# A change to a kernel

A Trainium2 kernel in Tile for eight cores. Each change is traced through the code before it is run; then its result is given, and at the end why.

## The inputs

From the reference program:

~~~python
D_MODEL = 1024
BATCH = 1
SEQ = 512
DEPTH = 2
CHUNK = 64
N_MEM = 256
HEAD_DIM = 64
A_HEADS = 6
A_WIDTH = A_HEADS * HEAD_DIM
A_DECAY_LORA = 32
A_ICLR_LORA = 32
A_VRES_LORA = 32
A_GATE_LORA = 64
A_GN_EPS = 64e-5
A_PROJ = 3 * A_WIDTH + A_DECAY_LORA + A_ICLR_LORA + A_GATE_LORA
B_HEADS = 6
B_WIDTH = B_HEADS * HEAD_DIM
B_PREV_CHUNKS = 8
B_BAND = (B_PREV_CHUNKS + 1) * CHUNK
REL_MAX = 256
N_REL = CHUNK - 1 + REL_MAX + 1
C_GROUPS = 4
C_GROUP_DIM = 64
C_WIDTH = C_GROUPS * C_GROUP_DIM
POOL_WINDOWS = (2, 4, 8, 16)
MIX_WIDTH = A_WIDTH + B_WIDTH + C_WIDTH
IN_PROJ = A_PROJ + 3 * B_WIDTH + C_WIDTH
X_HEADS = 4
X_HEAD_DIM = D_MODEL // X_HEADS
D_FF = 2816
RMS_EPS = 1e-6
NEG_INF = -1e30
kernel_name = "hybrid_rwkv7_chunkattn_pool_macaron"
~~~

The reference program's inputs, by name, type and shape, before any split over the cores:

~~~text
x: bfloat16 [1, 512, 1024]
mem: bfloat16 [1, 256, 1024]
norm_ffn1: bfloat16 [2, 1024]
ffn1_wi: bfloat16 [2, 1024, 5632]
ffn1_wo: bfloat16 [2, 2816, 1024]
norm_mix: bfloat16 [2, 1024]
w_in: bfloat16 [2, 1024, 2688]
w_out: bfloat16 [2, 1024, 1024]
a_mu: bfloat16 [2, 1280]
a_w0: bfloat16 [2, 384]
a_w_up: bfloat16 [2, 32, 384]
a_a0: bfloat16 [2, 384]
a_a_up: bfloat16 [2, 32, 384]
a_g_up: bfloat16 [2, 64, 384]
a_k_k: bfloat16 [2, 384]
a_k_a: bfloat16 [2, 384]
a_r_k: bfloat16 [2, 6, 64]
a_gn_g: bfloat16 [2, 384]
a_gn_b: bfloat16 [2, 384]
a_v0: bfloat16 [1, 384]
a_v_down: bfloat16 [1, 384, 32]
a_v_up: bfloat16 [1, 32, 384]
b_q_gain: bfloat16 [2, 64]
b_k_gain: bfloat16 [2, 64]
b_rel_bias: bfloat16 [2, 6, 320]
c_pool_w: bfloat16 [2, 4, 64, 64]
c_pool_scale: bfloat16 [2, 256]
norm_cross: bfloat16 [2, 1024]
norm_mem: bfloat16 [2, 1024]
x_wq: bfloat16 [2, 1024, 1024]
x_wkv: bfloat16 [2, 1024, 2048]
x_wo: bfloat16 [2, 1024, 1024]
x_q_gain: bfloat16 [2, 256]
x_k_gain: bfloat16 [2, 256]
norm_ffn2: bfloat16 [2, 1024]
ffn2_wi: bfloat16 [2, 1024, 5632]
ffn2_wo: bfloat16 [2, 2816, 1024]
~~~

## The kernel

This version passes the check below. Parts that the changes do not touch are left out, as marked.

~~~python
import numpy as np
import ml_dtypes
import concourse.bass as bass
from concourse import mybir
from concourse.kernels.custom_comms import mesh
BF = mybir.dt.bfloat16
H = mybir.dt.float16
FR = mybir.dt.float32r
F32 = mybir.dt.float32
I32 = mybir.dt.int32
ALU = mybir.AluOpType
ACT = mybir.ActivationFunctionType
AX = mybir.AxisListType.X
G8 = [list(range(8))]
W8 = ("core_a", "core_b", "hbm")
L, D, T, DFF = 2, 1024, 512, 2816
HT = 256
FS = DFF // 8
FJ = [(0, 128), (128, 128), (256, 96)]
EPS = 1e-6
GN_EPS = 64e-5
EM = float(np.exp(-0.5))
# ... lines 23 to 38 left out
    same = (p // 64) == (f // 64)
# ... lines 40 to 58 left out
def _bands():
    i = np.arange(128)
    p, f = i[:, None], i[None, :]
    out = np.zeros((2, 128, 6, 128), np.float32)
    for c, wins in enumerate(((2, 4), (8, 16))):
        for g, win in enumerate(wins):
            inw = (p <= f) & (p > f - win)
            cnt = np.minimum(f + 1, win).astype(np.float32)
            out[c, :, 3 * g + 0] = inw / cnt - (p == f)
            out[c, :, 3 * g + 1] = inw / float(win) - (p == f)
            out[c, :, 3 * g + 2] = ((p - 128) > (f - win)) / float(win)
    return out.reshape(2, 128, 768).astype(np.float16)
def _relsel():
    x = np.arange(640)
    idx = np.clip(511 - x, -63, 256) + 63
    j = np.zeros((384, 640), np.float32)
    j[idx, x] = 1.0
    return j.astype(ml_dtypes.bfloat16)
def kernel(tc, ins, outs):
    nc = tc.nc
    V, S, G, PE, SY = nc.vector, nc.scalar, nc.gpsimd, nc.tensor, nc.sync
    pid = nc.s_assert_within(SY.snap(SY.partition_id()), 0, 7, skip_runtime_bounds_check_because='core index is in 0..7')
    s6 = nc.s_assert_within(SY.snap((pid + 2) >> 3), 0, 1, skip_runtime_bounds_check_because='core index is in 0..7')
    s7 = nc.s_assert_within(SY.snap((pid + 1) >> 3), 0, 1, skip_runtime_bounds_check_because='core index is in 0..7')
    hd = nc.s_assert_within(SY.snap(pid - s6 - s7), 0, 5, skip_runtime_bounds_check_because='core index is in 0..7')
# ... lines 84 to 87 left out
    bdram = nc.inline_tensor(_bands(), name="k_bands")
# ... lines 89 to 96 left out
    erev = nc.dram_tensor("k_erev", [L, 640], BF)
    import contextlib
    es = contextlib.ExitStack()
    with es:
# ... lines 101 to 106 left out
        w1 = es.enter_context(tc.sbuf_pool(name="w1", bufs=1))
# ... lines 108 to 110 left out
        def P(shape, dt, tag):
            return cp.tile(shape, dt, name=tag, tag=tag)
        ONE = set("mvg mvT mvd mdv nhd fsg oxb oot xsq xpr nst nhf nhl xqT nsq mk2 mt1 mav mkr".split())
        def W(shape, dt, tag):
            return (w1 if tag in ONE else wk).tile(shape, dt, name=tag, tag=tag)
        def W3(shape, tag):
            return w3.tile(shape, FR, name=tag, tag=tag)
        def RX(shape, tag, dt=H):
            return rx.tile(shape, dt, name=tag, tag="rx")
        def W1(shape, tag, dt=H, name=None):
            return w1.tile(shape, dt, name=name or tag, tag=tag)
        def ps(pool, shape, dt=F32, tag="t"):
            return pool.tile(shape, dt, name=f"ps_{tag}", tag=tag)
        def acc():
            return ps(pacc, [128, 512], F32, "acc")
        def sm(shape=(128, 512), dt=F32):
            t = ps(psm, [128, 512] if dt == F32 else [128, 1024], dt, "sm" if dt == F32 else "sm")
            return t
        def rw():
            return ps(prw, [128, 512], F32, "rw")
        NF = cn.index("tot") + 1
        con = P([128, (len(cn) - NF) * 128], BF, "con")
        conl = RX([128, NF * 128], "conl", BF)
        SY.dma_start(out=conl[:], in_=cdram[:, 0:NF * 128])
        SY.dma_start(out=con[:], in_=cdram[:, NF * 128:])
        conr = P([128, NF * 128], FR, "conr")
        V.tensor_copy(out=conr[:], in_=conl[:])
        CR = {n: conr[:, i * 128:(i + 1) * 128] for i, n in enumerate(cn[:NF])}
        C = {n: con[:, i * 128:(i + 1) * 128] for i, n in enumerate(cn[NF:])}
        ident = C["identb"]
        ones = C["onesb"]
        identR = CR["ident"]
        ident32 = identR.bitcast(F32)
        onesR = CR["ones"]
        istackR = CR["istack"][:, 0:64]
        identH = P([128, 128], H, "identH")
        V.tensor_copy(out=identH[:], in_=ident)
        identH = identH[:]
        xin = RX([128, 4, 128], "xin", BF)
        SY.dma_start(out=xin[:], in_=ins["x"][0].rearrange("(i p) f -> p i f", p=128))
        grow = P([24, 128], BF, "grow")
        for n, nm in enumerate(("norm_ffn1", "norm_mix", "norm_cross", "norm_ffn2")):
            SY.dma_start(out=grow[2 * n:2 * n + 2, :], in_=ins[nm][:, :])
        SY.dma_start(out=grow[8:24, :], in_=ins["norm_mem"].rearrange("l (k p) -> (l k) p", p=128))
        seln = P([128, 2], F32, "seln")
        SY.dma_start(out=seln[:], in_=sdram[bass.ds(pid, 1), :, :].rearrange("o p c -> (o p) c"))
        lscale = P([128, 1], F32, "lscale")
        SY.dma_start(out=lscale[:], in_=ldram[:, :])
        wt = {}
        pend = []
        def wtile(key, shape):
            nm = key[0].replace("ffn1", "ffn").replace("ffn2", "ffn")
            pool, tag = (wp, nm) if nm in ("ffn_wi", "ffn_wo") else \
                (cp, nm)
            wt[key] = pool.tile(shape, BF, name="w_" + "_".join(map(str, key)), tag="w_" + tag)
            return wt[key]
        def q(fn):
            pend.append(fn)
        def dma(out, in_):
            return SY.dma_start(out=out, in_=in_)
        def load_wi(l, nm):
            t = wtile((nm + "_wi", l), [128, 8, 2 * FS])
            src = ins[nm + "_wi"][l].rearrange("(k p) f -> p k f", p=128)
            for k in range(0, 8, 4):
                for c in (0, 1):
                    q(lambda k=k, c=c: dma(t[:, k:k + 4, c * FS:(c + 1) * FS],
                                           src[:, k:k + 4, bass.ds(pid * FS + c * DFF, FS)]))
        def load_wo(l, nm):
            t = wtile((nm + "_wo", l), [128, 8, 3, 128])
            src = ins[nm + "_wo"][l].rearrange("(r h) c -> h r c", h=FS)
            for j, (o, n) in enumerate(FJ):
                q(lambda j=j, o=o, n=n: dma(t[0:n, :, j, :], src[o:o + n]))
        def load_mix(l):
            t = wtile(("win", l), [128, 8, 512])
            src = ins["w_in"][l].rearrange("(k p) f -> p k f", p=128)
            cols = [(0, 64 * pid, 64), (64, 64 * pid + 384, 64),
                    (128, vcol + 768, 64), (192, 1152, 128),
                    (320, 64 * pid + 1280, 64), (384, 64 * pid + 1664, 64),
                    (448, acol + 2048, 64)]
            for o, c, n in cols:
                if isinstance(c, int):
                    q(lambda o=o, c=c, n=n: dma(t[:, :, o:o + n], src[:, :, c:c + n]))
                else:
                    q(lambda o=o, c=c, n=n: dma(t[:, :, o:o + n], src[:, :, bass.ds(c, n)]))
        def load_wout(l):
            t = wtile(("wout", l), [128, 8, 128])
            s = ins["w_out"][l]
            q(lambda: dma(t[0:64, 0:6, :], s[0:384].rearrange("(h p) c -> p h c", p=64)))
            q(lambda: dma(t[64:128, 0:6, :], s[384:768].rearrange("(h p) c -> p h c", p=64)))
            q(lambda: dma(t[:, 6:8, :], s[768:1024].rearrange("(h p) c -> p h c", p=128)))
        def load_kv(l):
            t = wtile(("xk", l), [128, 8, 256])
            src = ins["x_wkv"][l].rearrange("(k p) f -> p k f", p=128)
            q(lambda: dma(t[:], src[:, :, bass.ds((pid >> 1) * 256, 256)]))
            t2 = wtile(("xv", l), [128, 8, 128])
            q(lambda: dma(t2[:], src[:, :, bass.ds(pid * 128 + 1024, 128)]))
            t3 = wtile(("xo", l), [128, 8, 128])
            q(lambda: dma(t3[:], ins["x_wo"][l].rearrange("(k p) c -> p k c", p=128)))
        def load_q(l):
            t = wtile(("xq", l), [128, 8, 256])
            q(lambda: dma(t[:], ins["x_wq"][l].rearrange("(k p) c -> p k c", p=128)))
        def pump(n, inst=None):
            for _ in range(min(n, len(pend))):
                d = pend.pop(0)()
                if inst is not None:
                    tc.add_manual_dep(d.ins, inst.ins.name,
                                      mybir.DependencyInfo(mybir.DependencyClass.Sync, mybir.DependencyReason.DATA),
                                      reason="pace")
        load_wi(0, "ffn1")
        pump(4)
        load_wo(0, "ffn1")
        pump(3)
        NV = 320 + 128 + 6 * 64 + 128
        rows, upb, bib, pwb, rels = {}, {}, {}, {}, {}
        for l in range(L):
            r = RX([1, NV + 128 + 512], f"row{l}", BF)
            rows[l] = r
            def rowload(o, n, src):
                SY.dma_start(out=r[0:1, o:o + n], in_=src)
            mu = ins["a_mu"][l:l + 1]
            rowload(0, 64, mu[:, bass.ds(64 * pid, 64)])
            rowload(64, 64, mu[:, bass.ds(64 * pid + 384, 64)])
            rowload(128, 64, mu[:, bass.ds(64 * pid + 768, 64)])
            rowload(192, 128, mu[:, 1152:1280])
            o = 320
            for nm in ("a_w0", "a_a0", "a_k_k", "a_k_a"):
                rowload(o, 64, ins[nm][l:l + 1, bass.ds(64 * hd, 64)])
                o += 64
            rowload(o, 64, ins["a_r_k"].rearrange("l h d -> l (h d)")[l:l + 1, bass.ds(64 * hd, 64)])
            o += 64
            for nm in ("a_gn_g", "a_gn_b"):
                rowload(o, 64, ins[nm][l:l + 1, bass.ds(64 * hd, 64)])
                o += 64
            rowload(o, 64, ins["a_v0"][0:1, bass.ds(64 * hd, 64)])
            o += 64
            rowload(o, 64, ins["b_q_gain"][l:l + 1, :])
            rowload(o + 64, 64, ins["b_k_gain"][l:l + 1, :])
            o += 128
            rowload(o, 128, ins["c_pool_scale"][l:l + 1, bass.ds(128 * s7, 128)])
            o += 128
            rowload(o, 256, ins["x_q_gain"][l:l + 1, :])
            rowload(o + 256, 256, ins["x_k_gain"][l:l + 1, :])
            u = P([128, 192], BF, f"upb{l}")
            V.memset(u[:], 0.0)
            SY.dma_start(out=u[0:32, 0:64], in_=ins["a_w_up"][l, :, bass.ds(64 * hd, 64)])
            SY.dma_start(out=u[32:64, 64:128], in_=ins["a_a_up"][l, :, bass.ds(64 * hd, 64)])
            SY.dma_start(out=u[64:128, 128:192], in_=ins["a_g_up"][l, :, bass.ds(64 * hd, 64)])
            upb[l] = u
            pw = P([128, 128], BF, f"pw{l}")
            V.memset(pw[:], 0.0)
            SY.dma_start(out=pw[0:64, 0:64],
                         in_=ins["c_pool_w"][l, bass.ds(2 * s7, 1)].rearrange("o c d -> (o c) d"))
            SY.dma_start(out=pw[64:128, 64:128],
                         in_=ins["c_pool_w"][l, bass.ds(2 * s7 + 1, 1)].rearrange("o c d -> (o c) d"))
            pwb[l] = pw
            rc = P([3, 128], BF, f"relc{l}")
            V.memset(rc[:], 0.0)
            rb = ins["b_rel_bias"][l, bass.ds(hd, 1), :]
            SY.dma_start(out=rc[0:2, :], in_=rb[:, 0:256].rearrange("o (k p) -> (o k) p", p=128))
            SY.dma_start(out=rc[2:3, 0:64], in_=rb[:, 256:320])
            rels[l] = rc
        vdn = P([64, 32], BF, "vdn")
        SY.dma_start(out=vdn[:], in_=ins["a_v_down"][0, bass.ds(64 * hd, 64), :])
        vup = P([32, 64], BF, "vup")
        SY.dma_start(out=vup[:], in_=ins["a_v_up"][0, :, bass.ds(64 * hd, 64)])
        bands = P([128, 768], H, "bands")
        q(lambda: dma(bands[:], bdram[bass.ds(s7, 1), :, :].rearrange("o p c -> (o p) c")))
        relj = RX([128, 3, 640], "relj", BF)
        dma(relj[:], rdram.rearrange("(k p) c -> p k c", p=128))
        memin = W1([128, 2, 1024], "B4", BF, "memin")
        q(lambda: dma(memin[:], ins["mem"][0].rearrange("(t p) f -> p t f", p=128)))
        load_mix(0)
        load_kv(0)
        load_wout(0)
        load_q(0)
        load_wi(0, "ffn2")
        load_wo(0, "ffn2")
        load_wi(1, "ffn1")
        load_kv(1)
        load_wo(1, "ffn1")
        load_mix(1)
        load_wout(1)
        load_q(1)
        load_wi(1, "ffn2")
        load_wo(1, "ffn2")
        gps = sm(dt=BF)
        PE.transpose(gps[:, 0:24], grow[0:24, :], ident[0:24, 0:24])
        gcol = P([128, 24], F32, "gcol")
        V.tensor_copy(out=gcol[:], in_=gps[:, 0:24])
        xr = [P([128, HT], F32, f"xr{h}") for h in range(2)]
        for h in range(2):
            xp = sm(dt=BF)
            for t in range(2):
                PE.transpose(xp[:, t * 128:(t + 1) * 128], xin[:, 2 * h + t, :], ident)
            V.tensor_copy(out=xr[h][:], in_=xp[:, 0:HT])
        meaner = P([8, 2], FR, "meaner")
        V.tensor_scalar(out=meaner[:], in0=onesR[0:8, 0:2].bitcast(F32), scalar1=1.0 / D, scalar2=None, op0=ALU.mult)
        isel = P([128, 128], BF, "isel")
        V.tensor_scalar(out=isel[:], in0=ident, scalar1=seln[:, 0:1], scalar2=None, op0=ALU.mult)
        vb = {}
        def prep_params(l):
            r = rows[l]
            NR = NV + 640
            t = W1([128, NR], "A4", BF, "vbt")
            tk = P([128, 704], BF, f"vb{l}")
            o = 0
            while o < NR:
                n = min(512, NR - o)
                p = sm()
                PE.matmul(p[:, 0:n], lhsT=ones[0:1, :], rhs=r[0:1, o:o + n], start=True, stop=True)
                S.copy(out=t[:, o:o + n], in_=p[:, 0:n])
                o += n
            V.tensor_copy(out=tk[:, 0:320], in_=t[:, 0:320])
            V.tensor_copy(out=tk[:, 320:704], in_=t[:, 448:832])
            d = {"mu": tk[:, 0:320]}
            V.tensor_scalar(out=tk[:, 128:192], in0=t[:, 128:192], scalar1=seln[:, 0:1], scalar2=None, op0=ALU.mult)
            o = 448
            for nm in ("kk", "ka", "rk", "gng", "gnb", "v0"):
                d[nm] = tk[:, o - 128:o - 64]
                o += 64
            gk = P([128, 64], F32, f"gk{l}")
            V.scalar_tensor_tensor(out=gk[:], in0=t[:, o:o + 64], scalar=8.0, in1=t[:, o + 64:o + 128],
                                   op0=ALU.mult, op1=ALU.mult)
            d["gk"] = gk
            o += 128
            pwh = P([128, 128], H, f"pwh{l}")
            V.scalar_tensor_tensor(out=pwh[:], in0=pwb[l][:], scalar=seln[:, 1:2], in1=t[:, o:o + 128],
                                   op0=ALU.mult, op1=ALU.mult)
            pwb[l] = pwh
            o += 128
            gx = P([128, 256], F32, f"gx{l}")
            V.scalar_tensor_tensor(out=gx[:], in0=t[:, o:o + 256], scalar=16.0, in1=t[:, o + 256:o + 512],
                                   op0=ALU.mult, op1=ALU.mult)
            d["gx"] = gx
            hk = P([128, 64], BF, f"hk{l}")
            V.tensor_scalar(out=hk[:], in0=d["ka"], scalar1=0.5, scalar2=None, op0=ALU.mult)
            ok = P([128, 64], F32, f"ok{l}")
            V.tensor_scalar(out=ok[:], in0=d["ka"], scalar1=-0.5, scalar2=1.0, op0=ALU.mult, op1=ALU.add)
            d["hk"], d["ok"] = hk, ok
            b = P([128, 192], BF, f"bib{l}")
            V.memset(b[:], 0.0)
            V.tensor_copy(out=b[0:1, 0:128], in_=r[0:1, 320:448])
            V.tensor_scalar(out=upb[l][64:128, 128:192], in0=upb[l][64:128, 128:192], scalar1=0.5, scalar2=None,
                            op0=ALU.mult)
            V.tensor_copy(out=b[64:128, 128:192], in_=upb[l][64:128, 128:192])
            bib[l] = b
            rp = sm(dt=BF)
            PE.transpose(rp[:, 0:3], rels[l][:], ident[0:3, 0:3])
            rT = W([128, 4], BF, "relT")
            V.tensor_copy(out=rT[:, 0:3], in_=rp[:, 0:3])
            ev = W1([1, 640], "pm0", BF, "erv")
            for o, n in ((0, 320), (320, 320)):
                p = sm()
                for k in range(3):
                    PE.matmul(p[0:1, 0:n], lhsT=rT[:, k:k + 1], rhs=relj[:, k, o:o + n],
                              start=(k == 0), stop=(k == 2))
                V.tensor_copy(out=ev[0:1, o:o + n], in_=p[0:1, 0:n])
            SY.dma_start(out=erev[l:l + 1, :], in_=ev[:])
            ms = P([128, 512], BF, f"mst{l}")
            e0 = erev[l:l + 1, 0:512]
            hank = bass.AP(e0.tensor, e0.offset, [[1, 128], [1, 512]])
            SY.dma_start(out=ms[:], in_=hank)
            V.memset(ms[64:128, 448:512], -1e30)
            d["mst"] = ms
            vb[l] = d
        def exchange(out, in_, pat="R p f -> S p R f", stream=None, rearrange=False):
            f = mesh.tile_mesh_alltoall_device if rearrange else mesh.tile_mesh_allgather_device
            f(tc, out, in_, pat, replica_groups=G8, stream=stream)
        def rsq(x, n, tag, np_=128):
            y = wk.tile([np_, n], F32, name="rsqy", tag="rsqy" + tag)
            V.tensor_scalar(out=y[:].bitcast(I32), in0=x.bitcast(I32), scalar1=-0.5, scalar2=1597463007.0,
                            op0=ALU.mult, op1=ALU.add)
            t = wk.tile([np_, n], F32, name="rsqt", tag="rsqt" + tag)
            for it in range(2):
                V.tensor_tensor(out=t[:], in0=y[:], in1=y[:], op=ALU.mult)
                V.scalar_tensor_tensor(out=t[:], in0=t[:], scalar=-0.5, in1=x, op0=ALU.mult, op1=ALU.mult)
                dst = x if it == 1 else y[:]
                V.scalar_tensor_tensor(out=dst, in0=t[:], scalar=1.5, in1=y[:], op0=ALU.add, op1=ALU.mult)
        def norm_send(h, gi, cross=False, lo=False):
            sq = W([128, HT], FR, "nsq")
            S.activation(out=sq[:], in_=xr[h][:], func=ACT.Square)
            p = sm()
            PE.matmul(p[0:1, 0:HT], lhsT=onesR[:, 0:1], rhs=sq[:], start=True, stop=True)
            st = W([1, HT], FR, "nst")
            V.tensor_copy(out=st[:], in_=p[0:1, 0:HT])
            st8 = W([8, HT], FR, "nst8")
            exchange(st8[:], st[:], "R p f -> S (R p) f", stream=f"n{h}")
            pc = sm()
            for t in range(2):
                PE.matmul(pc[:, 2 * t:2 * t + 2], lhsT=st8[:, t * 128:(t + 1) * 128], rhs=meaner[:], start=True, stop=True)
            xs = W([128, 2], F32, "nxs")
            V.tensor_scalar(out=xs[:], in0=pc[:, 0:4:2], scalar1=EPS, scalar2=None, op0=ALU.add)
            rsq(xs[:], 2, "n")
            dgt = W([128, 2, 128], FR, "ndg")
            for t in range(2):
                V.tensor_scalar(out=dgt[:, t, :], in0=ident, scalar1=xs[:, t:t + 1], scalar2=None, op0=ALU.mult)
            rs = sm()
            PE.matmul(rs[:, 0:HT], lhsT=onesR, rhs=dgt[:].rearrange("p a b -> p (a b)"), start=True, stop=True)
            hn = W([128, HT], H, "nhn")
            V.scalar_tensor_tensor(out=hn[:], in0=xr[h][:], scalar=gcol[:, gi:gi + 1], in1=rs[:, 0:HT],
                                   op0=ALU.mult, op1=ALU.mult)
            if cross:
                hd4 = W([128, 8, 128], H, "nhd")
                V.tensor_copy(out=hd4[:].rearrange("p (a b) f -> p a (b f)", a=4),
                              in_=hn[:].unsqueeze(1).to_broadcast([128, 4, HT]))
                ht = RX([128, 8, 128], "xht")
                exchange(ht[:], hd4[:], "R p S f -> S p R f", stream=f"s{h}", rearrange=True)
            else:
                ht = RX([128, 8, HT], "ht")
                exchange(ht[:], hn[:], stream=f"s{h}")
            if lo:
                hf = W([128, HT], F32, "nhf")
                V.scalar_tensor_tensor(out=hf[:], in0=xr[h][:], scalar=gcol[:, gi:gi + 1], in1=rs[:, 0:HT],
                                       op0=ALU.mult, op1=ALU.mult)
                hl = W([128, HT], H, "nhl")
                V.tensor_tensor(out=hl[:], in0=hf[:], in1=hn[:], op=ALU.subtract)
                htl = RX([128, 8, HT], "htl")
                exchange(htl[:], hl[:], stream=f"s{h}")
                return ht, htl
            return ht
        def ffn_in(l, nm, h, ht):
            w = wt[(nm + "_wi", l)]
            hid = [RX([128, 8, HT], f"hid{j}") for j in range(3)]
            for j, (o, n) in enumerate(FJ):
                pg = acc()
                pu = acc()
                for k in range(8):
                    PE.matmul(pg[0:n, 0:HT], lhsT=w[:, k, o:o + n], rhs=ht[:, k, :], start=(k == 0), stop=(k == 7))
                for k in range(8):
                    PE.matmul(pu[0:n, 0:HT], lhsT=w[:, k, FS + o:FS + o + n], rhs=ht[:, k, :],
                              start=(k == 0), stop=(k == 7))
                th = W([128, HT], F32, "fth")
                a = S.activation(out=th[0:n], in_=pg[0:n, 0:HT], func=ACT.Tanh, scale=0.5)
                sg = W([128, HT], F32, "fsg")
                V.scalar_tensor_tensor(out=sg[0:n], in0=th[0:n], scalar=1.0, in1=pg[0:n, 0:HT],
                                       op0=ALU.add, op1=ALU.mult)
                hh = W([128, HT], H, f"fhh{j}")
                V.scalar_tensor_tensor(out=hh[0:n], in0=sg[0:n], scalar=0.5, in1=pu[0:n, 0:HT],
                                       op0=ALU.mult, op1=ALU.mult)
                exchange(hid[j][0:n], hh[0:n, :], stream=f"h{j}")
                pump(1, a)
            return hid
        def ffn_out(l, nm, h, hid):
            w = wt[(nm + "_wo", l)]
            po = acc()
            i = 0
            for j, (o, n) in enumerate(FJ):
                for r in range(8):
                    PE.matmul(po[:, 0:HT], lhsT=w[0:n, r, j, :], rhs=hid[j][0:n, r, :],
                              start=(i == 0), stop=(i == 23))
                    i += 1
            a = V.scalar_tensor_tensor(out=xr[h][:], in0=po[:, 0:HT], scalar=0.5, in1=xr[h][:],
                                       op0=ALU.mult, op1=ALU.add)
            pump(1, a)
        mt = P([128, 8, 256], BF, "memT")
        memrs = P([128, 2], F32, "memrs")
        memek = P([128, 2], F32, "memek")
        membc = P([128, 256], F32, "membc")
        def mem_setup():
            scr = W1([128, 2, 1024], "A4", BF, "memh")
            for t in range(2):
                S.activation(out=scr[:, t, :], in_=memin[:, t, :], func=ACT.Square, accum_out=memrs[:, t:t + 1])
            V.tensor_scalar(out=memrs[:], in0=memrs[:], scalar1=1.0 / D, scalar2=EPS, op0=ALU.mult, op1=ALU.add)
            V.tensor_scalar(out=memek[:], in0=memrs[:], scalar1=256 * EPS, scalar2=None, op0=ALU.mult)
            rsq(memrs[:], 2, "n")
            dgt = W([128, 2, 128], FR, "ndg")
            for t in range(2):
                V.tensor_scalar(out=dgt[:, t, :], in0=ident, scalar1=memrs[:, t:t + 1], scalar2=None, op0=ALU.mult)
            rs = sm()
            PE.matmul(rs[:, 0:256], lhsT=onesR, rhs=dgt[:].rearrange("p a b -> p (a b)"), start=True, stop=True)
            V.tensor_copy(out=membc[:], in_=rs[:, 0:256])
            for t in range(2):
                p = sm(dt=BF)
                for k in range(8):
                    PE.transpose(p[:, k * 128:(k + 1) * 128], memin[:, t, k * 128:(k + 1) * 128], ident)
                S.copy(out=mt[:, :, t * 128:(t + 1) * 128], in_=p[:].rearrange("p (k m) -> p k m", k=8))
        def mem_layer(l):
            ml = [W1([128, 8, 256], "A4", BF, "ml"), W1([128, 8, 256], "B4", BF, "mll")]
            for k in range(8):
                gc = gcol[:, 8 + 8 * l + k:9 + 8 * l + k]
                V.tensor_scalar(out=ml[0][:, k, :], in0=mt[:, k, :], scalar1=gc, scalar2=None, op0=ALU.mult)
                V.scalar_tensor_tensor(out=ml[1][:, k, :], in0=mt[:, k, :], scalar=gc, in1=ml[0][:, k, :],
                                       op0=ALU.mult, op1=ALU.subtract)
            kf = W([128, 2, 256], FR, "mE")
            for t in range(2):
                p = acc()
                for k in range(16):
                    PE.matmul(p[:, 0:256], lhsT=ml[k // 8][:, k % 8, t * 128:(t + 1) * 128],
                              rhs=wt[("xk", l)][:, k % 8, :], start=(k == 0), stop=(k == 15))
                sc = W([128, 256], F32, "mbk")
                ss = W([128, 1], F32, "kss")
                S.activation(out=sc[:], in_=p[:, 0:256], func=ACT.Square, accum_out=ss[:])
                V.tensor_tensor(out=ss[:], in0=ss[:], in1=memek[:, t:t + 1], op=ALU.add)
                rsq(ss[:], 1, "1")
                V.scalar_tensor_tensor(out=kf[:, t, :], in0=p[:, 0:256], scalar=ss[:], in1=vb[l]["gx"][:],
                                       op0=ALU.mult, op1=ALU.mult)
            kT = P([128, 2, 256], FR, "kT")
            p = sm()
            for dt_ in range(2):
                for t in range(2):
                    o = dt_ * 256 + t * 128
                    PE.matmul(p[:, o:o + 128], lhsT=kf[:, t, dt_ * 128:(dt_ + 1) * 128], rhs=identR,
                              start=True, stop=True)
            V.tensor_copy(out=kT[:], in_=p[:, 0:512].rearrange("p (a b) -> p a b", a=2))
            p = acc()
            for k in range(16):
                PE.matmul(p[:, 0:256], lhsT=wt[("xv", l)][:, k % 8, :], rhs=ml[k // 8][:, k % 8, :],
                          start=(k == 0), stop=(k == 15))
            vt = w1.tile([128, 256], H, name="vt", tag="vt")
            V.tensor_tensor(out=vt[:], in0=p[:, 0:256], in1=membc[:], op=ALU.mult)
            va = W1([128, 8, 256], "A4", H, "va")
            exchange(va[:], vt[:], stream="mem")
            vp = P([128, 8, 128], H, "vp")
            for hh in range(4):
                p = acc()
                for t in range(2):
                    for dt_ in range(2):
                        PE.matmul(p[:, t * 128:(t + 1) * 128], lhsT=va[:, 2 * hh + dt_, t * 128:(t + 1) * 128],
                                  rhs=wt[("xo", l)][:, 2 * hh + dt_, :], start=(dt_ == 0), stop=(dt_ == 1))
                S.copy(out=vp[:, 2 * hh:2 * hh + 2, :], in_=p[:, 0:256].rearrange("p (a b) -> p a b", a=2))
            return kT, vp
# ... lines 532 to 586 left out
        def bc(ap, n):
            return ap.unsqueeze(1).to_broadcast([128, n, ap.shape[-1]])
        def mixer(l, h, ht, stt):
# ... lines 590 to 597 left out
            for t in range(2):
# ... lines 599 to 608 left out
                a = V.tensor_tensor(out=pm[:], in0=pp[:, 0:320], in1=d["mu"], op=ALU.mult)
# ... lines 610 to 622 left out
                qk.append(qkt)
                PE.matmul(pp[:, 0:320], lhsT=CR["shift"], rhs=pm[:], start=False, stop=(i == 0),
                          skip_group_check=True)
                if i > 0:
                    PE.matmul(pp[:, 0:320], lhsT=CR["carry"], rhs=stt["pm"][(i + 1) % 2][:], start=False, stop=True,
                              skip_group_check=True)
                S.copy(out=pr[:, t, :], in_=pp[:, 0:320])
            rr, kk_, vv = pr[:, :, 0:64], pr[:, :, 64:128], pr[:, :, 128:192]
            lp = sm()
            for t in range(2):
                PE.matmul(lp[:, t * 128:(t + 1) * 128], lhsT=pr[:, t, 192:320], rhs=identR, start=True, stop=True)
            lo = W([128, 256], H, "mlo")
            S.activation(out=lo[:], in_=lp[:, 0:256], func=ACT.Tanh, scale=lscale[:])
            V.tensor_copy(out=lo[32:64, :], in_=lp[32:64, 0:256])
            zz = sm()
            for t in range(2):
                o = t * 192
                PE.matmul(zz[:, o:o + 192], lhsT=lo[:, t * 128:(t + 1) * 128], rhs=upb[l][:], start=True, stop=False)
                PE.matmul(zz[:, o:o + 192], lhsT=ones, rhs=bib[l][:], start=False, stop=True)
            zv = zz[:, 0:384].rearrange("p (a b) -> p a b", a=2)
            tz = W([128, 2, 128], F32, "mtz")
            S.activation(out=tz[:], in_=zv[:, :, 0:128], func=ACT.Tanh, scale=0.5)
            gS = W([128, 2, 64], F32, "mgS")
            S.copy(out=gS[:], in_=zv[:, :, 128:192])
            if l == 0:
                V.tensor_copy(out=vfirst[h][:], in_=vv)
            else:
                vT = sm()
                for t in range(2):
# ... lines 652 to 657 left out
                vds = W([32, 256], H, "mvd")
                V.tensor_scalar(out=vds[:], in0=vd[0:32, 0:256], scalar1=seln[0:32, 0:1], scalar2=None, op0=ALU.mult)
                vda = RX([32, 8, 256], "mvda")
                exchange(vda[:], vds[:], stream=f"s{h}")
                vg = sm()
# ... lines 663 to 683 left out
            E = W([128, 2, 4, 64], F32, "mE")
# ... lines 685 to 710 left out
            X = W([128, 2, 128], FR, "mX")
# ... lines 712 to 719 left out
            for c in range(2):
                r0 = slice(64 * c, 64 * c + 64)
                for t in range(2):
                    V.tensor_tensor(out=bkb[r0, t, :, c, :], in0=bk[r0, t],
                                    in1=E[r0, t, 2, :].unsqueeze(1).to_broadcast([64, 2, 64]), op=ALU.mult)
            dg = W([128, 2, 2, 64], FR, "mdg")
            for t in range(2):
                V.tensor_tensor(out=dg[:, t], in0=ident.rearrange("p (a b) -> p a b", a=2),
                                in1=bc(E[:, t, 3, :], 2), op=ALU.mult)
            tT = []
# ... lines 730 to 737 left out
            NM = W1([128, 2, 2, 256], "A4" if h == 0 else "B4", FR, "mNM")
            Lp = W3([128, 2, 2, 128], "mL")
            for t in range(2):
                p1 = sm()
                PE.matmul(p1[:, 0:256], lhsT=tT[t][:, 256:384], rhs=tT[t][:, 0:256], start=True, stop=True)
                PE.matmul(p1[:, 256:512], lhsT=tT[t][:, 384:512], rhs=tT[t][:, 0:256], start=True, stop=True)
                V.tensor_tensor(out=NM[:, t], in0=p1[:].rearrange("p (a b) -> p a b", a=2),
                                in1=bc(mk, 2), op=ALU.mult)
                p2 = sm()
                PE.matmul(p2[:, 0:128], lhsT=tT[t][:, 0:128], rhs=tT[t][:, 256:384], start=True, stop=True)
                V.tensor_tensor(out=Lp[:, t, 0, :], in0=p2[:, 0:128], in1=C["mL"], op=ALU.mult)
            pmv = sm()
            for t in range(2):
                PE.matmul(pmv[:, t * 64:(t + 1) * 64], lhsT=NM[:, t, 1, 0:128], rhs=vv[:, t, :], start=True, stop=True)
            V.tensor_copy(out=X[:, :, 64:128], in_=pmv[:, 0:128].rearrange("p (a b) -> p a b", a=2))
            Lc = [Lp[:, t, 0, :] for t in range(2)]
            LTc = [NM[:, t, 0, 0:128] for t in range(2)]
            px = prw.tile([128, 512], F32, name="ps_px", tag="rw")
            PE.matmul(px[:, 0:256], lhsT=identR, rhs=X[:].rearrange("p a b -> p (a b)"), start=True, stop=True)
            for lev in range(6):
                if lev < 5:
                    pl = sm()
                    plv = pl[:].rearrange("p (a c b) -> p a c b", a=2, c=2)
                    for t in range(2):
                        PE.matmul(plv[:, t, 0], lhsT=LTc[t], rhs=Lc[t], start=True, stop=True)
                    for t in range(2):
                        PE.matmul(plv[:, t, 1], lhsT=Lc[t], rhs=LTc[t], start=True, stop=True)
                    Ln = W3([128, 2, 2, 128], "mL")
                    S.copy(out=Ln[:, :, 0], in_=plv[:, :, 0])
                    V.tensor_copy(out=Ln[:, :, 1], in_=plv[:, :, 1])
                for t in range(2):
                    PE.matmul(px[:, t * 128:t * 128 + 128], lhsT=LTc[t], rhs=X[:, t, :], start=False, stop=True,
                              skip_group_check=True)
                Xn = W([128, 2, 128], FR, "mX")
                S.copy(out=Xn[:], in_=px[:, 0:256].rearrange("p (a b) -> p a b", a=2))
                X = Xn
                if lev < 5:
                    Lc = [Ln[:, t, 0, :] for t in range(2)]
                    LTc = [Ln[:, t, 1, :] for t in range(2)]
            pq = sm()
            for t in range(2):
                o = t * 128
                PE.matmul(pq[0:64, o:o + 128], lhsT=X[:, t, 0:64], rhs=NM[:, t, 0, 128:256], start=True, stop=False)
                PE.matmul(pq[0:64, o:o + 128], lhsT=identR[0:64, 0:64], rhs=tT[t][:, 128:256], start=False, stop=True)
                PE.matmul(pq[0:64, 256 + o:256 + o + 128], lhsT=X[:, t, 0:64], rhs=bkb[:, t, 0], start=True, stop=False)
                PE.matmul(pq[0:64, 256 + o:256 + o + 128], lhsT=istackR, rhs=dg[:, t], start=False, stop=True)
            Qm = Qmh[h]
            QG = W([64, 256], FR, "mQG")
# ... lines 786 to 859 left out
            for t in range(2):
                i = 2 * h + t
                for g in range(2):
                    o = pp2[64 * g:64 * g + 64, t * 128:(t + 1) * 128]
                    bo_ = 3 * g + (0 if i == 0 else 1)
                    PE.matmul(o, lhsT=vraw[:, i, 64 * g:64 * g + 64], rhs=bands[:, bo_ * 128:(bo_ + 1) * 128],
                              start=True, stop=(i == 0))
                    if i > 0:
                        PE.matmul(o, lhsT=vraw[:, i - 1, 64 * g:64 * g + 64],
                                  rhs=bands[:, (3 * g + 2) * 128:(3 * g + 3) * 128], start=False, stop=True)
            pl_ = W([128, 256], H, "mpl")
            S.copy(out=pl_[:], in_=pp2[:, 0:256])
            pyT = sm()
            for t in range(2):
                o = t * 128
                PE.matmul(pyT[:, o:o + 128], lhsT=yab[:, t, :], rhs=isel[:], start=True, stop=False)
                PE.matmul(pyT[:, o:o + 128], lhsT=pwb[l][:], rhs=pl_[:, o:o + 128], start=False, stop=True)
            yT = W([128, 256], H, "myT")
            S.copy(out=yT[:], in_=pyT[:, 0:256])
            ya = RX([128, 8, HT], "mya")
            exchange(ya[:], yT[:], stream=f"y{h}")
            pz = acc()
            for r in range(8):
                PE.matmul(pz[:, 0:HT], lhsT=wt[("wout", l)][:, r, :], rhs=ya[:, r, :], start=(r == 0), stop=(r == 7))
            a = V.tensor_tensor(out=xr[h][:], in0=pz[:, 0:HT], in1=xr[h][:], op=ALU.add)
            pump(2, a)
        mask = con[:, (cn.index("mLT") - NF) * 128:(cn.index("mLT") - NF + 2) * 128]
        def network():
            hts = [norm_send(h, 0) for h in range(2)]
            prep_params(0)
            prep_params(1)
            for l in range(L):
                hid = []
                for h in range(2):
                    hid.append(ffn_in(l, "ffn1", h, hts[h]))
                if l == 0:
                    mem_setup()
                mh = []
                for h in range(2):
                    ffn_out(l, "ffn1", h, hid[h])
                    mh.append(norm_send(h, 2 + l, lo=(l == 0)))
                if l == 0:
                    pump(20)
                stt = {"vraw": w1.tile([128, 4, 128], H, name="vraw", tag="vraw"),
                       "kT": w1.tile([64, 512], F32, name="akT", tag="akT"),
                       "pm": [w1.tile([128, 320], FR, name=f"pm{z}", tag=f"pm{z}") for z in range(2)],
                       "mask": mask}
                xh = []
                for h in range(2):
                    mixer(l, h, mh[h], stt)
                    xh.append(norm_send(h, 4 + l, cross=True))
                kx = mem_layer(l)
                fh = []
                for h in range(2):
                    cross(l, h, xh[h], *kx)
                    fh.append(norm_send(h, 6 + l))
                hid = []
                for h in range(2):
                    hid.append(ffn_in(l, "ffn2", h, fh[h]))
                hts = []
                for h in range(2):
                    ffn_out(l, "ffn2", h, hid[h])
                    if l + 1 < L:
                        hts.append(norm_send(h, l + 1))
                if l == 0:
                    pump(100)
            assert not pend
        network()
        for h in range(2):
            xb = W([128, HT], BF, "mpl")
            V.tensor_copy(out=xb[:], in_=xr[h][:])
            p = sm(dt=BF)
            for t in range(2):
                PE.transpose(p[:, t * 128:(t + 1) * 128], xb[:, t * 128:(t + 1) * 128], ident)
            ot = W([128, 256], BF, "myT")
            S.copy(out=ot[:], in_=p[:, 0:256])
            oa = RX([128, 8, 2, 128], "ooa", BF)
            exchange(oa[:].rearrange("p r t f -> p r (t f)"), ot[:], stream=f"s{h}")
            for t in range(2):
                SY.dma_start(out=outs[0][0, h * 256 + t * 128:h * 256 + (t + 1) * 128, :].rearrange(
                    "p (r f) -> p r f", r=8), in_=oa[:, :, t, :])
~~~

## The check

Each version is built for the chip and then run in the instruction-level simulator with its race detector on. The run must end, and the outputs must be finite and agree with the reference within bounds. A version can fail by a data race, a semaphore race, a deadlock, NaN or inf, wrong values, a read of memory that it has not written, or a refusal by the build. The simulator fills memory that was never written with NaN and refuses most reads of bytes that still belong to an earlier tile. Tile gives a tile its slot at its first write; tiles of one tag take their slots in the order in which the code first writes them, while other ready work may be reordered; a deadlock over slots is found when the kernel is built. The race detector takes semaphore waits and drains, with what follows from them, as order. Queue order serves between TensorE's matmuls and transposes, except in the row-tile case below; on another engine it does not order a compute instruction's write after an earlier compute instruction's read, whatever the distance. It also counts as data races, when nothing orders them, two engines on one PSUM bank and 32-partition quadrant, reads included; two matmuls from different row tiles of one tiling mode into one bank and quadrant; and two Pool instructions in which different Q7 cores both read or both write the same 16 partitions, the cores being counted from each operand's start partition. A wait on an engine's compute instruction covers its earlier compute instructions. Most reads of SBUF or PSUM bytes last written under another tensor's name are refused, padding included.

## Change 1, to the kernel above

~~~diff
--- before.py
+++ after.py
@@ -128,6 +128,8 @@
             return t
         def rw():
             return ps(prw, [128, 512], F32, "rw")
+        xin = RX([128, 4, 128], "xin", BF)
+        SY.dma_start(out=xin[:], in_=ins["x"][0].rearrange("(i p) f -> p i f", p=128))
         NF = cn.index("tot") + 1
         con = P([128, (len(cn) - NF) * 128], BF, "con")
         conl = RX([128, NF * 128], "conl", BF)
@@ -146,8 +148,6 @@
         identH = P([128, 128], H, "identH")
         V.tensor_copy(out=identH[:], in_=ident)
         identH = identH[:]
-        xin = RX([128, 4, 128], "xin", BF)
-        SY.dma_start(out=xin[:], in_=ins["x"][0].rearrange("(i p) f -> p i f", p=128))
         grow = P([24, 128], BF, "grow")
         for n, nm in enumerate(("norm_ffn1", "norm_mix", "norm_cross", "norm_ffn2")):
             SY.dma_start(out=grow[2 * n:2 * n + 2, :], in_=ins[nm][:, :])
@@ -211,7 +211,10 @@
             q(lambda: dma(t[:], ins["x_wq"][l].rearrange("(k p) c -> p k c", p=128)))
         def pump(n, inst=None):
             for _ in range(min(n, len(pend))):
-                d = pend.pop(0)()
+                fn = pend.pop(0)
+                if fn is None:
+                    continue
+                d = fn()
                 if inst is not None:
                     tc.add_manual_dep(d.ins, inst.ins.name,
                                       mybir.DependencyInfo(mybir.DependencyClass.Sync, mybir.DependencyReason.DATA),
@@ -221,76 +224,81 @@
         load_wo(0, "ffn1")
         pump(3)
         NV = 320 + 128 + 6 * 64 + 128
-        rows, upb, bib, pwb, rels = {}, {}, {}, {}, {}
+        NR = NV + 640
+        row = RX([2, NR], "row", BF)
+        def rowload(o, n, src):
+            SY.dma_start(out=row[:, o:o + n], in_=src)
+        mu = ins["a_mu"]
+        SY.dma_start(out=row[:, 0:192].rearrange("l (c x) -> l c x", c=3),
+                     in_=mu[:, 0:1152].rearrange("l (c x) -> l c x", c=3)[:, :, bass.ds(64 * hd, 64)])
+        rowload(192, 128, mu[:, 1152:1280])
+        o = 320
+        for nm in ("a_w0", "a_a0", "a_k_k", "a_k_a"):
+            rowload(o, 64, ins[nm][:, bass.ds(64 * hd, 64)])
+            o += 64
+        rowload(o, 64, ins["a_r_k"].rearrange("l h d -> l (h d)")[:, bass.ds(64 * hd, 64)])
+        o += 64
+        for nm in ("a_gn_g", "a_gn_b"):
+            rowload(o, 64, ins[nm][:, bass.ds(64 * hd, 64)])
+            o += 64
+        V.memset(row[:, o:o + 64], 0.0)
+        rowload_v0 = o
+        o += 64
+        rowload(o, 64, ins["b_q_gain"][:, :])
+        rowload(o + 64, 64, ins["b_k_gain"][:, :])
+        o += 128
+        rowload(o, 128, ins["c_pool_scale"][:, bass.ds(128 * s7, 128)])
+        o += 128
+        rowload(o, 256, ins["x_q_gain"][:, :])
+        rowload(o + 256, 256, ins["x_k_gain"][:, :])
+        SY.dma_start(out=row[0:1, rowload_v0:rowload_v0 + 64], in_=ins["a_v0"][0:1, bass.ds(64 * hd, 64)])
+        SY.dma_start(out=row[1:2, rowload_v0:rowload_v0 + 64], in_=ins["a_v0"][0:1, bass.ds(64 * hd, 64)])
+        upa = P([128, L, 192], BF, "upa")
+        V.memset(upa[:], 0.0)
+        SY.dma_start(out=upa[0:32, :, 0:64], in_=ins["a_w_up"][:, :, bass.ds(64 * hd, 64)].rearrange("l k c -> k l c"))
+        SY.dma_start(out=upa[32:64, :, 64:128],
+                     in_=ins["a_a_up"][:, :, bass.ds(64 * hd, 64)].rearrange("l k c -> k l c"))
+        SY.dma_start(out=upa[64:128, :, 128:192],
+                     in_=ins["a_g_up"][:, :, bass.ds(64 * hd, 64)].rearrange("l k c -> k l c"))
+        pwa = P([128, L, 128], BF, "pwa")
+        V.memset(pwa[:], 0.0)
+        for g in range(2):
+            SY.dma_start(out=pwa[64 * g:64 * g + 64, :, 64 * g:64 * g + 64],
+                         in_=ins["c_pool_w"][:, bass.ds(2 * s7 + g, 1)].rearrange("l o c d -> (o c) l d"))
+        relc = P([3, L, 128], BF, "relc")
+        V.memset(relc[:], 0.0)
+        rb = ins["b_rel_bias"][:, bass.ds(hd, 1), :].rearrange("l o x -> (o l) x")
+        SY.dma_start(out=relc[0:2, :, :], in_=rb[:, 0:256].rearrange("l (k p) -> k l p", p=128))
+        SY.dma_start(out=relc[2:3, :, 0:64], in_=rb[:, 256:320].unsqueeze(0))
+        upb, bib, pwb = {}, {}, {}
         for l in range(L):
-            r = RX([1, NV + 128 + 512], f"row{l}", BF)
-            rows[l] = r
-            def rowload(o, n, src):
-                SY.dma_start(out=r[0:1, o:o + n], in_=src)
-            mu = ins["a_mu"][l:l + 1]
-            rowload(0, 64, mu[:, bass.ds(64 * pid, 64)])
-            rowload(64, 64, mu[:, bass.ds(64 * pid + 384, 64)])
-            rowload(128, 64, mu[:, bass.ds(64 * pid + 768, 64)])
-            rowload(192, 128, mu[:, 1152:1280])
-            o = 320
-            for nm in ("a_w0", "a_a0", "a_k_k", "a_k_a"):
-                rowload(o, 64, ins[nm][l:l + 1, bass.ds(64 * hd, 64)])
-                o += 64
-            rowload(o, 64, ins["a_r_k"].rearrange("l h d -> l (h d)")[l:l + 1, bass.ds(64 * hd, 64)])
-            o += 64
-            for nm in ("a_gn_g", "a_gn_b"):
-                rowload(o, 64, ins[nm][l:l + 1, bass.ds(64 * hd, 64)])
-                o += 64
-            rowload(o, 64, ins["a_v0"][0:1, bass.ds(64 * hd, 64)])
-            o += 64
-            rowload(o, 64, ins["b_q_gain"][l:l + 1, :])
-            rowload(o + 64, 64, ins["b_k_gain"][l:l + 1, :])
-            o += 128
-            rowload(o, 128, ins["c_pool_scale"][l:l + 1, bass.ds(128 * s7, 128)])
-            o += 128
-            rowload(o, 256, ins["x_q_gain"][l:l + 1, :])
-            rowload(o + 256, 256, ins["x_k_gain"][l:l + 1, :])
-            u = P([128, 192], BF, f"upb{l}")
-            V.memset(u[:], 0.0)
-            SY.dma_start(out=u[0:32, 0:64], in_=ins["a_w_up"][l, :, bass.ds(64 * hd, 64)])
-            SY.dma_start(out=u[32:64, 64:128], in_=ins["a_a_up"][l, :, bass.ds(64 * hd, 64)])
-            SY.dma_start(out=u[64:128, 128:192], in_=ins["a_g_up"][l, :, bass.ds(64 * hd, 64)])
-            upb[l] = u
-            pw = P([128, 128], BF, f"pw{l}")
-            V.memset(pw[:], 0.0)
-            SY.dma_start(out=pw[0:64, 0:64],
-                         in_=ins["c_pool_w"][l, bass.ds(2 * s7, 1)].rearrange("o c d -> (o c) d"))
-            SY.dma_start(out=pw[64:128, 64:128],
-                         in_=ins["c_pool_w"][l, bass.ds(2 * s7 + 1, 1)].rearrange("o c d -> (o c) d"))
-            pwb[l] = pw
-            rc = P([3, 128], BF, f"relc{l}")
-            V.memset(rc[:], 0.0)
-            rb = ins["b_rel_bias"][l, bass.ds(hd, 1), :]
-            SY.dma_start(out=rc[0:2, :], in_=rb[:, 0:256].rearrange("o (k p) -> (o k) p", p=128))
-            SY.dma_start(out=rc[2:3, 0:64], in_=rb[:, 256:320])
-            rels[l] = rc
+            upb[l] = upa[:, l, :]
         vdn = P([64, 32], BF, "vdn")
         SY.dma_start(out=vdn[:], in_=ins["a_v_down"][0, bass.ds(64 * hd, 64), :])
         vup = P([32, 64], BF, "vup")
         SY.dma_start(out=vup[:], in_=ins["a_v_up"][0, :, bass.ds(64 * hd, 64)])
         bands = P([128, 768], H, "bands")
-        q(lambda: dma(bands[:], bdram[bass.ds(s7, 1), :, :].rearrange("o p c -> (o p) c")))
         relj = RX([128, 3, 640], "relj", BF)
         dma(relj[:], rdram.rearrange("(k p) c -> p k c", p=128))
         memin = W1([128, 2, 1024], "B4", BF, "memin")
+        load_mix(0)
+        q(lambda: dma(bands[:], bdram[bass.ds(s7, 1), :, :].rearrange("o p c -> (o p) c")))
+        load_wout(0)
         q(lambda: dma(memin[:], ins["mem"][0].rearrange("(t p) f -> p t f", p=128)))
-        load_mix(0)
         load_kv(0)
-        load_wout(0)
         load_q(0)
+        load_wo(0, "ffn2")
         load_wi(0, "ffn2")
-        load_wo(0, "ffn2")
+        load_mix(1)
+        pend.extend([None] * 6)
+        load_wout(1)
+        load_kv(1)
+        load_q(1)
+        pend.extend([None] * 2)
         load_wi(1, "ffn1")
-        load_kv(1)
+        q(None)
         load_wo(1, "ffn1")
-        load_mix(1)
-        load_wout(1)
-        load_q(1)
+        pend.extend([None] * 8)
         load_wi(1, "ffn2")
         load_wo(1, "ffn2")
         gps = sm(dt=BF)
@@ -309,15 +317,15 @@
         V.tensor_scalar(out=isel[:], in0=ident, scalar1=seln[:, 0:1], scalar2=None, op0=ALU.mult)
         vb = {}
         def prep_params(l):
-            r = rows[l]
-            NR = NV + 640
+            sl = W([2, 128], BF, "selL")
+            V.tensor_copy(out=sl[:], in_=ident[0:2, l:l + 1].to_broadcast([2, 128]))
             t = W1([128, NR], "A4", BF, "vbt")
             tk = P([128, 704], BF, f"vb{l}")
             o = 0
             while o < NR:
                 n = min(512, NR - o)
                 p = sm()
-                PE.matmul(p[:, 0:n], lhsT=ones[0:1, :], rhs=r[0:1, o:o + n], start=True, stop=True)
+                PE.matmul(p[:, 0:n], lhsT=sl[:], rhs=row[:, o:o + n], start=True, stop=True)
                 S.copy(out=t[:, o:o + n], in_=p[:, 0:n])
                 o += n
             V.tensor_copy(out=tk[:, 0:320], in_=t[:, 0:320])
@@ -334,7 +342,7 @@
             d["gk"] = gk
             o += 128
             pwh = P([128, 128], H, f"pwh{l}")
-            V.scalar_tensor_tensor(out=pwh[:], in0=pwb[l][:], scalar=seln[:, 1:2], in1=t[:, o:o + 128],
+            V.scalar_tensor_tensor(out=pwh[:], in0=pwa[:, l, :], scalar=seln[:, 1:2], in1=t[:, o:o + 128],
                                    op0=ALU.mult, op1=ALU.mult)
             pwb[l] = pwh
             o += 128
@@ -349,13 +357,13 @@
             d["hk"], d["ok"] = hk, ok
             b = P([128, 192], BF, f"bib{l}")
             V.memset(b[:], 0.0)
-            V.tensor_copy(out=b[0:1, 0:128], in_=r[0:1, 320:448])
+            V.tensor_copy(out=b[0:1, 0:128], in_=t[0:1, 320:448])
             V.tensor_scalar(out=upb[l][64:128, 128:192], in0=upb[l][64:128, 128:192], scalar1=0.5, scalar2=None,
                             op0=ALU.mult)
             V.tensor_copy(out=b[64:128, 128:192], in_=upb[l][64:128, 128:192])
             bib[l] = b
             rp = sm(dt=BF)
-            PE.transpose(rp[:, 0:3], rels[l][:], ident[0:3, 0:3])
+            PE.transpose(rp[:, 0:3], relc[:, l, :], ident[0:3, 0:3])
             rT = W([128, 4], BF, "relT")
             V.tensor_copy(out=rT[:, 0:3], in_=rp[:, 0:3])
             ev = W1([1, 640], "pm0", BF, "erv")
@@ -448,7 +456,7 @@
                 V.scalar_tensor_tensor(out=hh[0:n], in0=sg[0:n], scalar=0.5, in1=pu[0:n, 0:HT],
                                        op0=ALU.mult, op1=ALU.mult)
                 exchange(hid[j][0:n], hh[0:n, :], stream=f"h{j}")
-                pump(1, a)
+                pump(2 if (l, nm) == (0, "ffn1") else 4 if (l, nm, h, j) == (0, "ffn2", 1, 2) else 1, a)
             return hid
         def ffn_out(l, nm, h, hid):
             w = wt[(nm + "_wo", l)]
@@ -461,7 +469,7 @@
                     i += 1
             a = V.scalar_tensor_tensor(out=xr[h][:], in0=po[:, 0:HT], scalar=0.5, in1=xr[h][:],
                                        op0=ALU.mult, op1=ALU.add)
-            pump(1, a)
+            pump(3 if (l, nm, h) == (0, "ffn2", 1) else 1, a)
         mt = P([128, 8, 256], BF, "memT")
         memrs = P([128, 2], F32, "memrs")
         memek = P([128, 2], F32, "memek")
@@ -637,7 +645,7 @@
             zz = sm()
             for t in range(2):
                 o = t * 192
-                PE.matmul(zz[:, o:o + 192], lhsT=lo[:, t * 128:(t + 1) * 128], rhs=upb[l][:], start=True, stop=False)
+                PE.matmul(zz[:, o:o + 192], lhsT=lo[:, t * 128:(t + 1) * 128], rhs=upb[l], start=True, stop=False)
                 PE.matmul(zz[:, o:o + 192], lhsT=ones, rhs=bib[l][:], start=False, stop=True)
             zv = zz[:, 0:384].rearrange("p (a b) -> p a b", a=2)
             tz = W([128, 2, 128], F32, "mtz")
@@ -745,7 +753,8 @@
                                 in1=bc(mk, 2), op=ALU.mult)
                 p2 = sm()
                 PE.matmul(p2[:, 0:128], lhsT=tT[t][:, 0:128], rhs=tT[t][:, 256:384], start=True, stop=True)
-                V.tensor_tensor(out=Lp[:, t, 0, :], in0=p2[:, 0:128], in1=C["mL"], op=ALU.mult)
+                a = V.tensor_tensor(out=Lp[:, t, 0, :], in0=p2[:, 0:128], in1=C["mL"], op=ALU.mult)
+                pump(1, a)
             pmv = sm()
             for t in range(2):
                 PE.matmul(pmv[:, t * 64:(t + 1) * 64], lhsT=NM[:, t, 1, 0:128], rhs=vv[:, t, :], start=True, stop=True)
@@ -764,7 +773,8 @@
                         PE.matmul(plv[:, t, 1], lhsT=Lc[t], rhs=LTc[t], start=True, stop=True)
                     Ln = W3([128, 2, 2, 128], "mL")
                     S.copy(out=Ln[:, :, 0], in_=plv[:, :, 0])
-                    V.tensor_copy(out=Ln[:, :, 1], in_=plv[:, :, 1])
+                    a = V.tensor_copy(out=Ln[:, :, 1], in_=plv[:, :, 1])
+                    pump(1, a)
                 for t in range(2):
                     PE.matmul(px[:, t * 128:t * 128 + 128], lhsT=LTc[t], rhs=X[:, t, :], start=False, stop=True,
                               skip_group_check=True)
@@ -886,20 +896,17 @@
         mask = con[:, (cn.index("mLT") - NF) * 128:(cn.index("mLT") - NF + 2) * 128]
         def network():
             hts = [norm_send(h, 0) for h in range(2)]
-            prep_params(0)
-            prep_params(1)
             for l in range(L):
                 hid = []
                 for h in range(2):
                     hid.append(ffn_in(l, "ffn1", h, hts[h]))
-                if l == 0:
-                    mem_setup()
+                    if l == 0 and h == 0:
+                        prep_params(0)
+                        prep_params(1)
                 mh = []
                 for h in range(2):
                     ffn_out(l, "ffn1", h, hid[h])
                     mh.append(norm_send(h, 2 + l, lo=(l == 0)))
-                if l == 0:
-                    pump(20)
                 stt = {"vraw": w1.tile([128, 4, 128], H, name="vraw", tag="vraw"),
                        "kT": w1.tile([64, 512], F32, name="akT", tag="akT"),
                        "pm": [w1.tile([128, 320], FR, name=f"pm{z}", tag=f"pm{z}") for z in range(2)],
@@ -908,6 +915,8 @@
                 for h in range(2):
                     mixer(l, h, mh[h], stt)
                     xh.append(norm_send(h, 4 + l, cross=True))
+                if l == 0:
+                    mem_setup()
                 kx = mem_layer(l)
                 fh = []
                 for h in range(2):
@@ -921,8 +930,6 @@
                     ffn_out(l, "ffn2", h, hid[h])
                     if l + 1 < L:
                         hts.append(norm_send(h, l + 1))
-                if l == 0:
-                    pump(100)
             assert not pend
         network()
         for h in range(2):
~~~

### Trace

1. Hunks in order.
 - `xin` moves ahead of `conl` (pool tag "rx").
 - `pump` accepts `None` entries.
 - `row0`/`row1` become one `row` [2, 1600] in "rx". `upb`, `pw`, `relc` become two-layer tiles `upa`, `pwa`, `relc`. `a_mu` is indexed by `hd` where it was `pid`.
 - The load queue is reordered, with `None` fillers.
 - `prep_params` selects a layer by `sl` (new tag "selL"), reads `pwa`, `relc`, and takes the bias row from `t`.
 - Pump counts change in `ffn_in` and `ffn_out`, and two pumps are added in `mixer`.
 - `zz` takes `upb[l]` as an access pattern.
 - `prep_params` moves behind the first `ffn_in`. `mem_setup` moves behind both layer-0 mixers (w1 tags "A4", "B4", PSUM tag "sm"). `pump(20)` and `pump(100)` go.

2. "rx" order. The first writes are now xin, conl, row, relj, then ht, ht, hid ×3. Before `prep_params` frees row and relj, the live set is row, relj, ht0, ht1, hid0, hid1, then hid2, whose source follows every read of ht0: 6 or 7 slots. The old code reached ht1 plus six hid at the same point of `ffn_in` h=1. The readers of row and relj also need no hid. `row` takes 3200 B per partition against 4096 for `ht`, so the slot does not grow.

3. Who writes `row`? NV = 960 and NR = 1600. Columns: 0:192 mu, 192:320, four of 64 to 576, r_k to 640, gn to 768, v0 768:832, gains to 960, pool to 1088, x gains to 1600. Everything is covered. The first mu DMA has shapes [2,3,64] on both sides, with source offsets 64·hd plus 0, 384, 768. The memset of the v0 columns is followed by both rows' DMAs, a tracked overwrite.

4. Does `hd` in place of `pid` change values? For pid 0 to 5, hd = pid. For pid 6, s6=1 and s7=0, giving hd 5; for pid 7, hd is also 5. On those cores `tk[:, 128:192]` is scaled by `seln[:, 0:1]`, and A's output passes through `isel`, scaled the same way. The contents of `seln` are left out, but its use there is as the A-head selector, and the old columns on those cores belonged to no head of theirs either. No fault is shown.

5. Layer selection. `sl` is column l of `ident[0:2]` broadcast to [2,128]. K=2, both operands bf16 at partition 0, product equals row l on all 128 partitions. `b[0:1, 0:128]` from `t[0:1, 320:448]` holds the same bf16 values. `relc[:, l, :]` is [3,128], transposed by `ident[0:3, 0:3]`, legal. `relc[0:2]` takes [2,2,128] and `relc[2:3, :, 0:64]` takes [1,2,64], matching their sources. `upa` and `pwa` are zeroed before their DMAs, and the DMA shapes agree.

6. Queue count. mix0 1–7, bands 8, wout0 9–11, memin 12, kv0 13–15, q0 16, wo 17–19, wi 20–23, mix1 24–30, None 31–36, wout1 37–39, kv1 40–42, q1 43, None 44–45, wi1 46–49, None 50, wo1 51–53, None 54–61, wi 62–65, wo 66–68. Pumps: `ffn_in` pops 6+6, so 12; `ffn_out` gives 14. Each mixer prints 2+5+2 = 9, giving 32. ffn2 pops 3+6, then 1+3, giving 45 at the end of layer 0.

7. Is 45 short of the 49 needed by layer-1 `ffn_in`? `a = V.tensor_tensor(out=pm[:]...` keeps its result just before left-out lines, and `cross` is left out. One pop there per t and two per cross would give 53 exactly. Those lines are not printed, so no verdict rests on them. Layer 1 prints 8+18 more, 71 ≥ 68, so `assert not pend` holds.

8. Weight slots. Some mix1 entries may be traced before mixer h=1 reads win0. The DMA then waits for win0's release, and those reads do not need win1. No cycle appears.

9. Moved `mem_setup`, tag "B4". w1 has `bufs=1`. `memin = W1(..., "B4", BF, "memin")` is first written by entry 12, popped in layer-0 `ffn_in` h=1. The next "B4" tile in code is `NM = W1([128, 2, 2, 256], "A4" if h == 0 else "B4", FR, "mNM")` in mixer(0,1). After it comes `mll`. So NM of h=1 gets its slot only once every access of memin is done.

10. Which accesses are those? The Squares `in_=memin[:, t, :]` and `PE.transpose(p[:, k * 128:(k + 1) * 128], memin[:, t, ...], ident)`, both in `mem_setup`, now behind mixer(0,1) in code. Can they be reordered ahead? The Squares write `scr` in "A4", which follows NM of h=0. That tile is read only within mixer(0,0), so the Squares can go early. "A4" closes without a cycle.

11. The transposes write `p = sm(dt=BF)`, PSUM tag "sm". Tiles of one tag are first written in code order. Ahead of that p stand mixer(0,1)'s later "sm" tiles, among them `pmv = sm()`, the five `pl`, `pq`, `pyT`, then those of `norm_send(1, 4, cross=True)`, and `rs` of `mem_setup`. The first writer of `pmv` is `PE.matmul(pmv[...], lhsT=NM[:, t, 1, 0:128], ...)`, which needs NM of h=1.

12. The chain closes: NM(h=1) waits for the release of memin; memin waits for its transposes; their PSUM tile comes in tag order after `pmv`; `pmv` waits for NM(h=1). More PSUM buffers do not help, since the order of first writes binds, not the number of slots. In the old order `mem_setup` stood before both mixers, so its "sm" tiles preceded `pmv` and memin was freed in time.

13. Can memin's first write slip behind NM(h=1)? It is ahead in code under the same tag, and the printed pumps alone reach entry 12 before any mixer. The cycle stands on every schedule.

14. Remaining moves. The `zz` operand `upb[l]` is `upa[:, l, :]`, [128,192], a valid rhs. "selL" adds 256 B per buffer, small. `erv` on "pm0" still precedes the mixer's `pm0` in code. The added mixer pumps hang DMAs on Vector instructions and carry nothing back.

15. Forecast: the slot cycle through "B4" and "sm" is met first, when the kernel is scheduled at build, before any value is computed. The open point of step 7 is only possible and ranks below it.

Verdict before the run: it deadlocks (chance of passing: 4 in 100).

### Result

The version deadlocked.

~~~text
concourse.bass_interp.DeadlockException: Deadlock detected!
Tile mNM_1424 (needed by I-1429, InstTensorTensor from kernel.py::752) is waiting for a slot of tag 'B4' of pool 'w1' (bufs=1); all of that tag's slots are held by memin_191.
If the tiles on a line above must be live at the same time, raise bufs= for their tag or give some of them another tag.
Core 0, ins I-1443, InstMatmult from kernel.py::760 deadlocked waiting for instruction I-1429, InstTensorTensor from kernel.py::752 to complete in instruction I-1443
Core 0, ins I-1444, InstMatmult from kernel.py::760 deadlocked waiting for instruction I-1437, InstTensorTensor from kernel.py::752 to complete in instruction I-1444
Core 0, ins I-1444, InstMatmult from kernel.py::760 deadlocked waiting for instruction I-1443, InstMatmult from kernel.py::760 to start in instruction I-1444
Core 0, ins I-1445, InstTensorCopy from kernel.py::761 deadlocked waiting for instruction I-1443, InstMatmult from kernel.py::760 to complete in instruction I-1445
Core 0, ins I-1445, InstTensorCopy from kernel.py::761 deadlocked waiting for instruction I-1444, InstMatmult from kernel.py::760 to complete in instruction I-1445
Core 0, ins I-1447, InstMatmult from kernel.py::765 deadlocked waiting for instruction I-1445, InstTensorCopy from kernel.py::761 to complete in instruction I-1447
Core 0, ins I-1449, InstMatmult from kernel.py::771 deadlocked waiting for instruction I-1429, InstTensorTensor from kernel.py::752 to complete in instruction I-1449
Core 0, ins I-1449, InstMatmult from kernel.py::771 deadlocked waiting for instruction I-1443, InstMatmult from kernel.py::760 to start in instruction I-1449
Core 0, ins I-1450, InstMatmult from kernel.py::771 deadlocked waiting for instruction I-1437, InstTensorTensor from kernel.py::752 to complete in instruction I-1450
Core 0, ins I-1450, InstMatmult from kernel.py::771 deadlocked waiting for ins
~~~

## Trying a fix

Steps 9 to 12 found it: tile mNM_1424 waits for tag 'B4', held by memin_191, and I-1443 (`pmv`) waits for I-1429; the message is cut afterwards. `mem_setup()` must precede mixer(0,1) in code; placing it between the mixers keeps most of its move.

~~~diff
--- before.py
+++ after.py
@@ -916,6 +916,6 @@
                     mixer(l, h, mh[h], stt)
                     xh.append(norm_send(h, 4 + l, cross=True))
-                if l == 0:
-                    mem_setup()
+                    if l == 0 and h == 0:
+                        mem_setup()
                 kx = mem_layer(l)
                 fh = []
~~~

The "sm" tiles of `mem_setup` now precede those of mixer(0,1), and `scr` in "A4" needs only the end of mixer(0,0), so memin is freed for NM of h=1. Queue positions and tile sizes stay. The main remaining risk is the open count of 45 against 49 before layer-1 `ffn_in`, which four likely left-out pumps would settle; a value fault in the merged loads is less likely. Chance of passing: 80 in 100.

The patched version passed the check.

The run confirms that the slot cycle is gone; the patched version was not run on a chip. The patch cures the fault and gives up half of the move, since `mem_setup` again precedes mixer(0,1). "`mem_setup()` must precede mixer(0,1)" is too strong: a tag of its own for `memin`, given space, or a load behind the mixers would also open the cycle. The "four likely left-out pumps" were a guess.

## Why change 1 failed

The deciding rule is the check's: tiles of one tag are first written in the order in which the code writes them. It binds the PSUM tiles of memin's transposes as well as the tiles of "B4". The first kernel was protected by its call of `mem_setup()` ahead of both layer-0 mixers, so memin's last reads needed no tile that stood behind NM of h=1.

On a chip. The build stops while the instructions are being ordered, so no program exists and nothing reaches a chip.

The trace in hindsight. The forecast was right, by the real cause; steps 9 to 12 decided it.

One count is incomplete. Step 7 says "Layer 1 prints 8+18 more, 71"; that leaves out the 8 pops with ffn2. Layer 1 prints 34, making 79 from 45. The conclusion, at least 68, stands.

Step 7's 53 pops by the end of layer 0 rested on left-out lines, and step 4 used `seln`, whose contents are left out. The patched version keeps the row loads, the queue and the pumps, so its pass settles the doubts of steps 2, 4, 7 and 8 for the check, though not the exact number 53.

To carry over. When a function that holds a tile's last reads moves behind code that takes the same single-buffer tag, check whether those reads can still issue first: follow every other tag they write, PSUM tiles included, in code order, for a tile whose writer needs the waiting slot.
